# A change to a kernel

A Trainium2 kernel in raw Bass. Each change is traced through the code before it is run; then its result is given, and at the end why.

## The inputs

From the reference program:

~~~python
D_MODEL = 1024
BATCH = 1
SEQ = 512
DEPTH = 1
D_CONV = D_MODEL
CONV_A_WIDTH = 3
EXPAND = 2
D_INNER = EXPAND * D_MODEL
HEAD_DIM = 64
N_HEADS = D_INNER // HEAD_DIM
N_GROUPS = 4
D_STATE = 128
SSD_CONV_WIDTH = 4
CHUNK = 128
D_XBC = D_INNER + 2 * N_GROUPS * D_STATE
D_FF = 2816
FFN_CONV_WIDTH = 3
N_IN = 2 * D_MODEL + 3 * D_CONV + D_INNER + D_XBC + N_HEADS
EPS = 1e-5
DT_MIN = 1e-3
DT_MAX = 1e-1
HGRN_KDIM = 128
HGRN_VDIM = 128
HGRN_HEADS = D_MODEL // HGRN_KDIM
HGRN_WIDTH = HGRN_HEADS * HGRN_KDIM
GLA_CHUNK = 64
SG_CHUNK = 128
SG_GROUP_CH = 128
SG_GROUPS = D_MODEL // SG_GROUP_CH
SG_WIDTH = SG_GROUPS * SG_GROUP_CH
IN_SPLITS = (HGRN_WIDTH, HGRN_WIDTH, HGRN_WIDTH, HGRN_WIDTH, HGRN_WIDTH,
             SG_WIDTH, SG_WIDTH, SG_WIDTH, D_MODEL, D_MODEL)
IN_WIDTH = 5 * HGRN_WIDTH + 3 * SG_WIDTH + 2 * D_MODEL
RMS_EPS = 1e-6
LN_EPS = 1e-5
LB_FLOOR = 1e-20
_drawn_inputs = setup_inputs
def setup_inputs(seed=0):
    out = dict(first_inputs(seed))
    for name, value in second_inputs(seed + 1).items():
        if name != "x":
            out[name + "_2"] = value
    return out
def setup_inputs(seed=0):
    import zlib
    import numpy as np
    out = dict(_drawn_inputs(seed))
    spreads = {}
    factors = {'ssd_conv_b': 3.712,
     'd_skip': 7.921,
     'ssd_norm_w': 5.303,
     'norm_ffn_w': 3.828,
     'ffn_conv_b': 5.904,
     'gnorm_w_2': 4.373,
     'ln_w_2': 6.084,
     'ln_b_2': 30.778,
     'b_s_2': 2.825}
    for name, (base, spread) in spreads.items():
        noise = np.random.default_rng([zlib.crc32(name.encode()), seed]).standard_normal(out[name].shape)
        drawn = base * np.exp(spread * noise) if base else spread * noise
        out[name] = __import__('jax').numpy.asarray(drawn.astype(out[name].dtype))
    for name, factor in factors.items():
        out[name] = (out[name] * factor).astype(out[name].dtype)
    return out
~~~

## The kernel

This version passes the check below. Parts that the changes do not touch are left out, as marked.

~~~python
from contextlib import ExitStack
import numpy as np
import concourse.bass as bass
from concourse import mybir
P = 128
T = 512
D = 1024
KT = D // P
D_INNER = 2 * D
HEADS = 32
HEAD_DIM = 64
GROUPS = 4
D_STATE = 128
D_XBC = D_INNER + 2 * GROUPS * D_STATE
D_FF = 2816
FT = D_FF // P
NCH = T // P
# ... lines 18 to 24 left out
ACCS = 3
# ... lines 26 to 46 left out
for _g in range(GROUPS):
# ... lines 48 to 54 left out
def third_uses():
    out = []
    for g in range(GROUPS):
        if g >= 2:
            out += [("stat", g - 2)]
        out += [("b", g), ("cb", g)] + [("x", g, j) for j in range(4)] + [("state", g)]
    return {k: n for n, k in enumerate(out + [("stat", 2), ("stat", 3)])}
# ... lines 62 to 106 left out
        return [[q] for q in range(STEPS)]
    assert n == STEPS - 2
    return [[q] for q in range(16)] + [[16, 17], [18, 19]]
def block_steps(h):
    steps = half_steps(h)
    return [(steps[2 * c][0], steps[2 * c + 1][-1]) for c in range(len(head_blocks(h)))]
LEVELS_AT = {0: (0,), 4: (1, 2), 9: (3, 4), 14: (5, 6)}
NLEV = 7
# ... lines 115 to 120 stand in the diff
    out = [("mean",)]
    for h in range(KT):
        out += [("values", h)]
        if MIXES[h]:
            out += [("mix", MIXES[h][0])]
        out += [("keys", h, 0)]
        if h == 0:
            out += [("var",)]
# ... lines 129 to 132 left out
def fourth_uses():
    out = []
    for h in range(KT):
        if h:
            out += [("stat", h - 1)]
        out += [("mix", j) for j in MIXES[h][:1]] + [("state", h, 0)]
        out += [("state", h, 1)] + [("mix", j) for j in MIXES[h][1:]]
    out += [("stat", KT - 1)]
# ... lines 141 to 162 left out
def build(nc, x_in, wall, par_in, consts_in, masks_in, ws_in, bs_in, spill, running, out):
    ctx = ExitStack()
    with ctx:
        base = [-(-nc.sbuf_base // 64) * 64]
        def place(name, shape, dtype, at):
            return nc.alloc_sbuf_tensor_at(name, shape, dtype, offset=at)
        def fixed(name, shape, dtype):
            size = int(np.prod(shape[1:])) * (1 if dtype == U8 else 4)
            at = base[0]
            base[0] += -(-size // 64) * 64
            return place(name, shape, dtype, at)
        def sem(name):
            return ctx.enter_context(nc.semaphore(name))
        lbc = fixed("lbc", [P, 6, 2 * KT], F32)
        ring_at = base[0]
        assert ring_at % 512 == 0, ring_at
        raw = fixed("raw", [P, RAW_RING, KT, P], F32)
        w_low = place("w_low", [P, RAW_RING, KT, P], F32R, ring_at)
        w_high = fixed("w_high", [P, HI_RING, KT, P], F32R)
        x_at = base[0]
        X = fixed("X", [P, KT, T], F32)
        act_at = base[0]
        u_high = fixed("u_high", [P, KT, T], F32R)
# ... lines 186 to 192 stand in the diff
        decay_b = fixed("decay_b", [P, NCH, HEADS], F32)
        acum_at = base[0]
        ws_t = fixed("ws_t", [P, KT, P], F32)
        sums = fixed("sums", [P, T], F32)
        eps = fixed("eps", [P, 4], F32)
        w_both = fixed("w_both", [P, KT], F32)
        F = base[0] + (ring_at - base[0]) % 2048
        K = 1024
# ... lines 201 to 205 left out
        a_high = place("a_high", [P, KT, T], F32R, F + 16 * K)
        a_low = place("a_low", [P, KT, T], F32R, F + 32 * K)
        Y = place("Y", [P, 2 * KT, T], F32, F + 16 * K)
        m_high = place("m_high", [P, KT, T], F32R, F + 16 * K)
        m_low = place("m_low", [P, KT, T], F32R, F + 32 * K)
        t0 = F + 48 * K
        stage = place("stage", [P, 2, 3, T], F32, t0)
        conv_p = place("conv_p", [P, T], F32, t0 + 12 * K)
        conv_o = place("conv_o", [P, T], F32, t0 + 14 * K)
        dtw = place("dtw", [HEADS, 8, T], F32, t0 + 22 * K)
        dsmall = place("dsmall", [HEADS, 2, NCH * HEADS], F32, t0 + 38 * K)
        y_high = place("y_high", [P, 2 * KT, T], F32R, t0)
        Bc = place("Bc", [P, T], F32, t0)
        Cc = [place(f"Cc{k}", [P, T], F32, t0 + (2 + 4 * k) * K) for k in range(2)]
        CBm = [place(f"CBm{k}", [P, NCH, P], F32, t0 + (4 + 4 * k) * K) for k in range(2)]
        xdt = place("xdt", [P, NCH, T], F32, t0 + 10 * K)
        xdec = place("xdec", [P, NCH - 1, T], F32, t0 + 18 * K)
        seg = [place(f"seg{k}", [P, T], F32, t0 + at * K) for k, at in enumerate((24, 26, 56, 58))]
        cexp = [place(f"cexp{k}", [P, T], F32, t0 + at * K) for k, at in enumerate((28, 30, 60, 62))]
# ... lines 225 to 230 stand in the diff
        early_high = place("early_high", [P, KT, T], F32R, t0 + 16 * K)
        early_low = place("early_low", [P, KT, T], F32R, t0 + 32 * K)
        y_low = place("y_low", [P, 2 * KT, T], F32R, act_at)
        f_high = place("f_high", [P, FT, T], F32R, F)
        f_low = place("f_low", [P, FT, T], F32R, F + 44 * K)
        h1_raw = place("h1_raw", [P, T], F32, F + 88 * K)
        h1_conv = place("h1_conv", [P, T], F32, F + 90 * K)
        h3_raw = place("h3_raw", [P, T], F32, F + 92 * K)
        sq = place("sq", [P, 2, T], F32, F + 94 * K)
        sq_b = place("sq_b", [P, 2, T], F32, F + 98 * K)
        rs = place("rs", [P, T], F32, F + 102 * K)
        sums_b = place("sums_b", [P, T], F32, F + 104 * K)
        scaled = place("scaled", [P, 2, T], F32, F + 106 * K)
        rs_square = place("rs_square", [P, T], F32, F + 113 * K)
# ... lines 245 to 247 left out
        zone = [F]
        def here(name, shape, dtype=F32):
            at = zone[0]
            zone[0] += -(-int(np.prod(shape[1:])) * 4 // 32) * 32
            return place(name, shape, dtype, at)
        VG = here("VG", [P, KT, T])
        bh_at = zone[0]
# ... lines 255 to 257 left out
        bl_at = zone[0]
# ... lines 259 to 265 left out
        ga_at = zone[0]
# ... lines 267 to 269 left out
        Q = here("Q", [P, 2, T])
        XL = here("XL", [P, 3, 2, T])
        ln_sq = [XL[:, 2, 0], XL[:, 2, 1]]
        v_tok = here("v_tok", [P, NCH, P])
        att = here("att", [P, T])
        edge_k = place("edge_k", [P, T], F32, tok_at)
        edge_q = here("edge_q", [P, 2, NCH - 1, P])
        Sd = here("Sd", [P, 2, NCH - 1, P])
        k_tok = here("k_tok", [P, NCH - 1, P])
# ... lines 279 to 285 stand in the diff
        tots = here("tots", [P, 2, 2, NCH])
        dtot = here("dtot", [P, 2, NCH])
        ext = [sums[:], here("ext_back", [P, T + 8])]
        end = (nc.sbuf_usable_end - NPAR * 4) // 64 * 64
        assert zone[0] <= end and F + 116 * K <= end, (zone[0], F, end)
        ps = [ctx.enter_context(nc.psum_tensor(f"bank{k}", [P, T], F32)) for k in range(8)]
        side = ps[ACCS:]
        landed = [sem(f"landed{s}") for s in range(RAW_RING)]
        hi_done, lo_done, block_done = sem("hi_done"), sem("lo_done"), sem("block_done")
        acc_free = [sem(f"acc_free{s}") for s in range(ACCS)]
        s_par, s_cst, s_masks, s_out = sem("s_par"), sem("s_cst"), sem("s_masks"), sem("s_out")
        s_x = [sem(f"s_x{k}") for k in range(KT // 2)]
        vstep, astep = sem("vstep"), sem("astep")
        s_init, s_fin = sem("s_init"), sem("s_fin")
        n_sq, n_sum, n_stat, n_root, n_prod = (sem(f"norm_{k}") for k in "sq sum stat root prod".split())
        v_gelu, s_moved = sem("v_gelu"), sem("s_moved")
        n_scaled, n_high, s_split = sem("norm_scaled"), sem("norm_high"), sem("s_split")
        a_used, a_split = sem("a_used"), sem("a_split")
        d_ln, d_acum, d_exp, d_done, d_turned, d_tok = (
            sem(f"dt_{k}") for k in "ln acum exp done turned tok".split())
        c_tap, c_silu = sem("conv_tap"), sem("conv_silu")
        s3_done, s3_free, st_done, st_taken, s_scaled = (
            sem(f"ssd_{k}") for k in "third third_free state state_taken scaled".split())
# ... lines 309 to 314 stand in the diff
        s_ws, s_bs, s_spill, s_back = sem("s_ws"), sem("s_bs"), sem("s_spill"), sem("s_back")
        lb_a, lb_v = sem("lb_a"), sem("lb_v")
        v_sum, v_cent, v_sq, v_added, v_rstd = (sem(f"ln_{k}") for k in "sum cent sq added rstd".split())
        visit = sem("visit")
        mx_scaled, mx_biased, mx_split = sem("mix_scaled"), sem("mix_biased"), sem("mix_split")
        t_done, t_free, f4_done, f4_free = sem("turn_done"), sem("turn_free"), sem("fourth_done"), sem("fourth_free")
# ... lines 321 to 326 stand in the diff
        class Chain:
            def __init__(self, eng, s):
                self.eng, self.s, self.k = eng, s, 0
            def mark(self, ins):
                self.k += 1
                ins.then_inc(self.s, 1)
                return self.k
            def until(self, k):
# ... lines 335 to 345 left out
        def third_bank(use):
            return side[3 * (THIRD[use] % 2)]
        def wait_third(eng, use):
            eng.wait_ge(s3_done, THIRD[use] + 1)
            wait_for(eng, s3_free, THIRD[use])
# ... lines 351 to 376 left out
        def _(pe):
# ... lines 378 to 416 left out
            def stat(n, both=False):
                pe.wait_ge(n_sum, KT * (n + 1))
                for part, total in enumerate((sums, sums_b)[:2 if both else 1]):
                    pe.matmul(side[part][:], ones, total[:], start=True, stop=True).then_inc(n_stat, 1)
            HALF = T // 2
            def last_block():
# ... lines 423 to 425 left out
                for half, acc in enumerate((bank(key), side[2])):
# ... lines 427 to 435 left out
            def last_stat(half):
                ts_ = slice(half * HALF, half * HALF + HALF)
                for count, s, total in ((3 * KT + KT - 1, n_sum, sums), (4 * KT + half, n_sq, sq[:, (KT - 1) % 2])):
                    pe.wait_ge(s, count)
                    ins = pe.matmul(side[half][:, 0:HALF], ones, total[:, ts_], start=s is n_sum, stop=s is n_sq)
                ins.then_inc(n_stat, 1)
            def turn(use, src, chunks):
                wait_for(pe, t_free, TURN[use])
                for n, c in enumerate(chunks):
                    ins = pe.transpose(side[2][:, n * P:(n + 1) * P], src[:, c * P:(c + 1) * P], ident)
                ins.then_inc(t_done, 1)
            def sum_of(use, src):
                wait_for(pe, t_free, TURN[use])
                pe.matmul(side[2][:], ones, src, start=True, stop=True).then_inc(t_done, 1)
# ... lines 450 to 452 left out
            for _ in range(4):
                pe.matmul(side[1][:], conv_p[:, 0:P], conv_p[:], start=True, stop=True)
# ... lines 455 to 457 left out
            stat(0)
# ... lines 459 to 466 left out
            for j in range(3):
                for c in range(NCH):
                    k = j * NCH + c
                    pe.transpose(side[0][:, k * HEADS:(k + 1) * HEADS], dtw[:, j, c * P:(c + 1) * P],
                                 cst[0:HEADS, 0, 0:HEADS])
            pe.matmul(side[1][:, 0:NCH * HEADS], cst[0:HEADS, 1], dsmall[:, 1],
# ... lines 473 to 476 left out
            def third(use):
                wait_for(pe, s3_free, THIRD[use] - 1)
                return third_bank(use)
            def turn_ssd(use, src, silu):
                pe.wait_ge(c_silu, silu + 1)
                bank3 = third(use)
                for c in range(NCH):
                    ins = pe.transpose(bank3[:, c * P:(c + 1) * P], src[:, c * P:(c + 1) * P], ident)
                ins.then_inc(s3_done, 1)
            def products(g):
                pe.wait_ge(c_silu, 6 * g + 2)
                bank3 = third(("cb", g))
# ... lines 489 to 491 left out
                ins.then_inc(s3_done, 1)
            def new_states(g):
                pe.wait_ge(s_scaled, 4 * g + 4)
                pe.wait_ge(s3_free, THIRD[("b", g)] + 1)
                for c in range(NCH - 1):
                    if c == 0:
                        pe.matmul(third(("state", g))[:], Btok[:, c], xdec[:, c], start=True, stop=True).then_inc(s3_done, 1)
                    else:
                        wait_for(pe, s_ytaken, 4 * (g - 1) + 2 + c)
                        pe.matmul(side[2 * c][:], Btok[:, c], xdec[:, c], start=True, stop=True).then_inc(st_done, 1)
            def heads_y(g, j):
# ... lines 503 to 507 left out
                y = side[2 if j % 2 == 0 else 4]
                for c in range(NCH):
                    cs = slice(c * P, (c + 1) * P)
                    last = []
                    for state in (False, True)[:2 if c else 1]:
                        for e in range(2):
                            h = 2 * j + e
                            rows = slice(HEAD_DIM * e, HEAD_DIM * e + HEAD_DIM)
                            hs = slice(h * HEAD_DIM, (h + 1) * HEAD_DIM)
                            if state:
                                ins = pe.matmul(y[rows, cs], xdec[:, c - 1, hs], cexp[h % 4][:, cs], start=False, stop=True)
                            else:
                                ins = pe.matmul(y[rows, cs], xdt[:, c, hs], seg[h % 4][:, cs], start=True, stop=c == 0)
                            last = last[-1:] + [ins]
# ... lines 522 to 529 stand in the diff
                if i == 4:
                    turn_ssd(("b", g), Bc, 6 * g)
                    products(g)
                for j in {6: (0, 1), 7: (2, 3)}.get(i, ()):
                    turn_ssd(("x", g, j), Y[:, 4 * g + j], 6 * g + 2 + j)
                if i == 8:
                    new_states(g)
                if i == 20:
                    group_sum(g)
            for n, key in enumerate(SSD_ZONE):
                wblock(key, U)
                for g in range(GROUPS):
                    after(g, n - TEN * g)
            pair_blocks(("s_out", 0, 0), ("s_out", 1, 0), (y_high, y_low), y_split, 0, stop=False,
                        between=lambda: group_sum(GROUPS - 1))
# ... lines 545 to 550 left out
            pair_blocks(("up1", 0), ("up3", 0), U, s_split, KT * FFN_ROWS, between=lambda: stat(1))
# ... lines 552 to 560 left out
            pair_blocks(("v", 0), ("v", 1), U, s_split, KT * SECOND_EARLY,
                        between=lambda: stat(2, both=True))
            N = (n_high_rows, n_low_rows)
            for key in PROLOGUE[2:]:
# ... lines 565 to 568 left out
                if key == ("f", 0):
                    pe.wait_ge(v_sum, 1)
                    sum_of(("mean",), mixed[:])
            def level(h, n):
# ... lines 573 to 576 left out
                for c in range(NCH):
                    for e in range(2):
# ... lines 579 to 581 left out
                        ins = pe.matmul(side[at % 2][half * e:half * e + half, to], XL[:, at % 3, 0, keys],
                                        XL[:, at % 3, 1, to], start=True, stop=True)
                ins.then_inc(x_mm, 1)
            def state(h, d):
                wait_for(pe, f4_free, FOURTH[("state", h, d)])
                pe.wait_ge(t_free, TURN[("keys", h, d)] + 1)
                for n in range(NCH - 1):
                    c = n if d == 0 else n + 1
                    ins = pe.matmul(side[4][:, n * P:(n + 1) * P], k_tok[:, n], v_tok[:, c], start=True, stop=True)
                ins.then_inc(f4_done, 1)
# ... lines 592 to 594 left out
            def mix(j):
                pe.wait_ge(t_free, TURN[("mix", j)] + 1)
                wait_for(pe, f4_free, FOURTH[("mix", j)])
                for n in range(NCH):
                    ins = pe.matmul(side[4][:, n * P:(n + 1) * P], vt[:, n], ws_t[:, j], start=True, stop=True)
                ins.then_inc(f4_done, 1)
            def output(h):
                pe.wait_ge(x_put, NLEV * (h + 1))
                pe.wait_ge(f4_free, FOURTH[("state", h, 1)] + 1)
                pe.wait_ge(e_mul, 2 * h + 2)
                wait_for(pe, o_taken, h)
                for c in range(NCH):
                    cs = slice(c * P, (c + 1) * P)
                    o = side[3][:, cs]
                    pe.matmul(o, v_tok[:, c], att[:, cs], start=True, stop=False)
                    if c > 0:
                        ins = pe.matmul(o, Sd[:, 0, c - 1], edge_q[:, 0, c - 1], start=False, stop=c == NCH - 1)
                    if c < NCH - 1:
                        ins = pe.matmul(o, Sd[:, 1, c], edge_q[:, 1, c], start=False, stop=True)
                ins.then_inc(o_mm, 1)
# ... lines 615 to 621 stand in the diff
                if q == 1:
                    if h:
                        output_sum(h - 1)
                    wait_taken(pe, ("i", h))
                    turn(("values", h), R[:, 2], range(NCH))
                if q == 5:
                    pe.wait_ge(e_key, 2 * h + 1)
                    turn(("keys", h, 0), edge_k, range(NCH - 1))
                if q == 6 and h == 0:
                    pe.wait_ge(v_added, KT)
                    sum_of(("var",), mixed[:])
                if q == 8:
                    state(h, 0)
# ... lines 635 to 637 left out
                if q == 14:
                    state(h, 1)
# ... lines 640 to 669 left out
        def _(act):
            link = Chain(act, astep)
            def high(n):
# ... lines 673 to 676 left out
                act.activation(w_high[:, n % HI_RING], raw[:, n % RAW_RING], ACT.Copy).then_inc(hi_done, 1)
            def ahead(key):
                high(AT[key] + AHEAD)
            def evac(key, out, func=ACT.Copy, rows=P, **kw):
                wait_block(act, key)
                give(act.activation(out, bank(key)[0:rows], func, **kw), key)
            def power(out, src, stat, scale, bias):
                act.wait_ge(n_stat, stat)
                link(act.activation(out[:], src, ACT.Ln, scale=scale, bias=bias))
                act.activation(out[:], out[:], ACT.Exp, scale=-0.5).then_inc(n_root, 1)
            def cast(n, k, out):
                act.wait_ge(n_scaled, ROOTED.index(n) * KT + k + 1)
                act.activation(out[:, k], scaled[:, k % 2], ACT.Copy).then_inc(n_high, 1)
            def high_row(k, weight, out):
                act.activation(out[:, k], X[:, k], ACT.Identity, scale=weight).then_inc(n_high, 1)
            def square(n, j, x, second=None):
# ... lines 693 to 695 left out
                ins = act.activation(sq[:, j % 2], x, ACT.Square)
                if second is not None:
                    ins = act.activation(sq_b[:, j % 2], x, ACT.Square, scale=second)
                ins.then_inc(n_sq, 1)
            act.preload_act_table_set(LOG_SET)
            def first_square(k):
                act.activation(sq_first[:, k], X[:, k], ACT.Square).then_inc(n_sq, 1)
# ... lines 703 to 720 left out
            power(rs, side[0][:], 1, 1.0 / D, eps[:, 0:1])
# ... lines 722 to 773 left out
            def first_tap(g, e):
                xt = g + (2 * KT if e == 0 else 2 * KT + GROUPS) if e < 2 else 4 * g + (e - 2)
                wait_block(act, conv_key(g, e))
                if e == 0 and g:
                    act.wait_ge(s3_done, THIRD[("cb", g - 1)] + 1)
# ... lines 779 to 795 left out
            def group_square(g, j):
                act.wait_ge(y_gated, 4 * g + j + 1)
                act.activation(zs[:, j] if j else gsum[:, g], Y[:, 4 * g + j], ACT.Square).then_inc(g_sq, 1)
            def group_root(g):
                roots_table()
                wait_third(act, ("stat", g))
                act.activation(gsum[:, g], third_bank(("stat", g))[:], ACT.Ln, scale=1.0 / (D_INNER // GROUPS),
                               bias=eps[:, 0:1]).then_inc(s3_free, 1)
                act.wait_ge(s3_free, THIRD[("stat", g)] + 1)
                act.activation(gsum[:, g], gsum[:, g], ACT.Exp, scale=-0.5).then_inc(g_root, 1)
            def gate_z(g, j):
                if g:
                    if j:
                        act.wait_ge(g_sum, 3 * (g - 1) + j)
# ... lines 810 to 812 left out
                ins = act.activation(zs[:, j], bank(("ssd_z", 4 * g + j))[:], ACT.Silu)
                give(ins, ("ssd_z", 4 * g + j))
                table[0] = "silu"
            def beside(g, i):
                if i == 5:
                    wait_third(act, ("b", g))
                    if g:
                        act.wait_ge(st_done, 2 * g)
# ... lines 821 to 829 stand in the diff
                    gate_z(g, i - 8)
                    gate_z(g, i - 7)
            for n, key in enumerate(SSD_ZONE):
                ahead(key)
                own, e = n // TEN, n % TEN - 1
                if own < GROUPS and 0 <= e < 6:
                    first_tap(own, e)
                for g in range(GROUPS):
                    beside(g, n - TEN * g)
                if key[0] == "gate_s":
                    for j in {2: (0, 1), 4: (2, 3), 6: (4, 5), 7: (6,)}.get(key[1], ()):
                        if j == 0:
                            act.wait_ge(st_done, 2 * GROUPS)
                        if j == 4:
                            act.wait_ge(y_gated, 4 * GROUPS - 3)
                        if j == 5:
                            act.wait_ge(g_sum, 3 * GROUPS - 2)
# ... lines 847 to 850 left out
                if own < GROUPS and e in (1, 3, 5):
                    conv_silu(own, e - 1)
                    conv_silu(own, e)
            def cast_y(k):
                act.wait_ge(y_normed, k + 1)
                if k == 0:
                    act.wait_ge(s3_done, THIRD[("cb", GROUPS - 1)] + 1)
# ... lines 858 to 860 left out
                act.activation(y_high[:, k], Y[:, k], ACT.Copy).then_inc(y_cast, 1)
            for k in range(3):
                cast_y(k)
            group_square(GROUPS - 1, 3)
            for m, key in enumerate(S_OUT):
                if m == 1:
                    for k in range(8, 12):
                        cast_y(k)
                    group_root(GROUPS - 1)
# ... lines 870 to 889 left out
            for j in range(FT):
                ahead(("up1", j))
                if j == 0:
                    power(rs, side[0][:], 2, 1.0 / D, eps[:, 0:1])
# ... lines 894 to 910 left out
            link(act.activation(rs[:], side[0][:], ACT.Ln, scale=1.0 / D, bias=eps[:, 0:1]))
# ... lines 912 to 948 left out
            def gate_low(h, ks):
                for d, e in enumerate((ext[0], back)):
                    link.until(ks[d])
                    act.activation(e, e, ACT.Ln, scale=lbcol(5, d, h), bias=lbcol(5, d, h)).then_inc(g_low, 1)
# ... lines 953 to 967 left out
            for c, key in enumerate(PROLOGUE):
# ... lines 969 to 974 left out
                elif c > V_EARLY:
                    before = PROLOGUE[c - 1]
                    evac(before, place_of(before), ACT.Gelu_apprx_tanh if before[0] == "v" else ACT.Copy)
                def ln_square(k):
                    act.wait_ge(v_cent, k + 1)
                    wait_for(act, v_added, k - 1)
                    act.activation(ln_sq[k % 2], VG[:, k], ACT.Square).then_inc(v_sq, 1)
                if key == ("b", 0):
                    act.wait_ge(t_done, TURN[("mean",)] + 1)
                    act.activation(ln_a[:], side[2][:], ACT.Copy, scale=1.0 / D).then_inc(t_free, 1)
# ... lines 985 to 1002 left out
            def rstd_of(h):
                act.wait_ge(f4_done, FOURTH[("stat", h)] + 1)
                act.activation(mixed[:], side[4][:], ACT.Ln, scale=1.0 / (P * P), bias=eps[:, 1:2]).then_inc(f4_free, 1)
                act.wait_ge(f4_free, FOURTH[("stat", h)] + 1)
                act.activation(mixed[:], mixed[:], ACT.Exp, scale=-0.5, bias=eps[:, 3:4]).then_inc(o_rstd, 1)
# ... lines 1008 to 1029 left out
            def key_copy(h, d):
                act.wait_ge(t_done, TURN[("keys", h, d)] + 1)
                if d == 1:
                    act.wait_ge(f4_done, FOURTH[("state", h, 0)] + 1)
                elif h > 0:
                    act.wait_ge(f4_done, FOURTH[("state", h - 1, 1)] + 1)
                act.activation(k_tok[:].rearrange("p c t -> p (c t)"), side[2][:, 0:(NCH - 1) * P], ACT.Copy).then_inc(t_free, 1)
            def at_step(h, q, state):
# ... lines 1038 to 1045 left out
                if q == 2:
                    act.wait_ge(t_done, TURN[("values", h)] + 1)
                    act.activation(v_tok[:].rearrange("p c t -> p (c t)"), side[2][:], ACT.Copy).then_inc(t_free, 1)
# ... lines 1049 to 1056 left out
                if q == 7 and h == 0:
                    act.wait_ge(t_done, TURN[("var",)] + 1)
                    act.activation(ln_a[:], side[2][:], ACT.Ln, scale=1.0 / D, bias=eps[:, 2:3]).then_inc(t_free, 1)
                    act.wait_ge(t_free, TURN[("var",)] + 1)
                    act.activation(ln_a[:], ln_a[:], ACT.Exp, scale=-0.5).then_inc(v_rstd, 1)
                if q == 7 and gate:
                    state["abs"] = gate_abs(h + 1)
                if q == 8 and gate:
                    gate_soft(h + 1, state["abs"])
                if q == 9 and gate:
                    state["floor"] = gate_floor(h + 1)
                if q == 10 and gate:
                    gate_low(h + 1, state["floor"])
# ... lines 1070 to 1077 left out
                for m, j in enumerate(MIXES[h]):
# ... lines 1079 to 1081 left out
                    if q == MIX_STEPS[m]["take"]:
                        act.wait_ge(t_done, TURN[("mix", j)] + 1)
                        if j:
                            act.wait_ge(f4_done, FOURTH[("mix", j - 1)] + 1)
                        act.activation(vt[:].rearrange("p c t -> p (c t)"), side[2][:], ACT.Copy).then_inc(t_free, 1)
                if q == 16:
                    end_of_head(h)
                if q == 17:
                    level_exp(h + 1, 0)
                if q == 18:
                    level_exp(h + 1, 1)
# ... lines 1093 to 1099 stand in the diff
                return key == head_blocks(h)[7] and key in sum(VISIT[h], [])
            before = (0, PROLOGUE[-1])
            for h in range(KT):
                first = {s[0]: key for key, s in zip(head_blocks(h), block_steps(h))}
                state = {}
                for q in range(STEPS):
                    if q in first:
                        key = first[q]
# ... lines 1108 to 1111 left out
                    at_step(h, q, state)
# ... lines 1113 to 1125 left out
            for half in range(2):
# ... lines 1127 to 1129 left out
                act.activation(sq[:, (KT - 1) % 2, ts_], X2[:, KT - 1, ts_], ACT.Square).then_inc(n_sq, 1)
                act.wait_ge(n_stat, 5 + half)
                link(act.activation(rs[:, ts_], side[half][:, 0:T // 2], ACT.Ln, scale=1.0 / D, bias=eps[:, 1:2]))
                act.activation(rs[:, ts_], rs[:, ts_], ACT.Exp, scale=-0.5).then_inc(n_root, 1)
        @block.vector
        def _(dve):
            link = Chain(dve, vstep)
            tt, stt, ts, cp = dve.tensor_tensor, dve.scalar_tensor_tensor, dve.tensor_scalar, dve.tensor_copy
            def low(n):
# ... lines 1139 to 1141 left out
                tt(w_low[:, n % RAW_RING], raw[:, n % RAW_RING], w_high[:, n % HI_RING].bitcast(F32),
                   ALU.subtract).then_inc(lo_done, 1)
            def ahead(key):
                low(AT[key] + AHEAD)
            def split(value, high, lowp, done):
                link(cp(high, value))
                tt(lowp, value, high.bitcast(F32), ALU.subtract).then_inc(done, 1)
# ... lines 1149 to 1163 left out
            def finish(n, k, high, lowp):
                dve.wait_ge(n_high, n * KT + k + 1)
                tt(lowp[:, k], scaled[:, k % 2], high[:, k].bitcast(F32), ALU.subtract).then_inc(s_split, 1)
            def low_row(n, k, weight, high, lowp):
                dve.wait_ge(n_high, n * KT + k + 1)
                stt(lowp[:, k], X[:, k], weight, high[:, k].bitcast(F32), ALU.mult, ALU.subtract).then_inc(s_split, 1)
# ... lines 1170 to 1213 left out
            for j in range(KT):
# ... lines 1215 to 1221 left out
                link(tt(conv_p[:], st[:, 0], st[:, 1], ALU.mult))
                if j < LATE:
                    link(tt(conv_p[:], conv_p[:], rs_square[:], ALU.mult))
                link(causal(conv_o[:], conv_p[:], [pcol("conv_a_w", k * KT + j) for k in range(3)]))
                if j < LATE:
                    low(8 + j)
                    link(tt(conv_o[:], conv_o[:], rs[:], ALU.mult))
                else:
# ... lines 1230 to 1236 stand in the diff
                dve.wait_ge(a_used, j + 1)
                split(conv_o[:], a_high[:, j], a_low[:, j], a_split)
                dve.wait_ge(a_split, j + 1)
            ahead(("dt", 0))
            dve.wait_ge(d_ln, 2)
            dt, acum, dec = dtw[:, 0], dtw[:, 1], dtw[:, 2]
            link(stt(dt, dtw[:, 3], 0.0, dtw[:, 4], ALU.max, ALU.add))
            link(ts(dtw[:, 5], dt, dsmall[:, 0, 0:1], -1.0, ALU.mult, ALU.mult))
# ... lines 1245 to 1248 left out
            tt(dec.rearrange("h (c t) -> h c t", t=P), a4[:, :, P - 1:P].to_broadcast([HEADS, NCH, P]), a4,
               ALU.subtract).then_inc(d_acum, 1)
# ... lines 1251 to 1258 left out
            link(cp(tok[:].rearrange("p a c h -> p (a c h)"), side[0][:, 0:3 * NCH * HEADS]))
            cp(decay_b[:].rearrange("p c h -> p (c h)"), side[1][:, 0:NCH * HEADS]).then_inc(d_tok, 1)
            def bounds():
                lbr = par[:, PCOL["lower_bounds_2"]:PCOL["lower_bounds_2"] + 2 * KT]
                tt(lbc[:, 1], lbr, lbr, ALU.subtract).then_inc(lb_v, 1)
# ... lines 1264 to 1266 left out
                link(tt(lbc[:, 0], lbc[:, 1], lbc[:, 1], ALU.subtract))
                link(ts(lbc[:, 5], lbc[:, 0], -1.0, 1.0, ALU.mult, ALU.add))
                link(cp(lbc[:, 1], lbc[:, 5]))
# ... lines 1270 to 1272 left out
                link(tt(lbc[:, 3], lbc[:, 2], lbc[:, 1], ALU.subtract))
                link(tt(lbc[:, 4], lbc[:, 1], lbc[:, 2], ALU.subtract))
# ... lines 1275 to 1284 left out
            def conv(g, e):
                key = (("ssd_b", g), ("ssd_c", g))[e] if e < 2 else ("ssd_x", 4 * g + e - 2)
                xt = g + (2 * KT if e == 0 else 2 * KT + GROUPS) if e < 2 else 4 * g + (e - 2)
# ... lines 1288 to 1295 left out
            def take_x(g, j):
                wait_third(dve, ("x", g, j))
                if g:
                    dve.wait_ge(s_y, 8 * (g - 1) + 2 * j + 2)
                src = third_bank(("x", g, j))[:].rearrange("p (c h d) -> p c h d", c=NCH, d=HEAD_DIM)
                h0 = 8 * g + 2 * j
                for which, dst, n in ((2, xdec, NCH - 1), (0, xdt, NCH)):
                    ins = tt(dst[:, 0:n, j * P:(j + 1) * P].rearrange("p c (h d) -> p c h d", d=HEAD_DIM), src[:, 0:n],
                             tok[:, which, 0:n, h0:h0 + 2].rearrange("p c (h o) -> p c h o", o=1).to_broadcast([P, n, 2, HEAD_DIM]),
                             ALU.mult)
# ... lines 1306 to 1313 stand in the diff
                    link(tt(xdec[:, k].rearrange("p (h d) -> p h d", d=HEAD_DIM),
                            xdec[:, k - 1].rearrange("p (h d) -> p h d", d=HEAD_DIM),
                            decay_b[:, k, heads].rearrange("p (h o) -> p h o", o=1).to_broadcast([P, 8, HEAD_DIM]), ALU.mult))
                    tt(xdec[:, k], xdec[:, k], side[2 * k][:], ALU.add).then_inc(st_taken, 1)
                    dve.wait_ge(st_taken, 2 * g + k)
            def differences(g, h):
                n = 8 * g + h
                dve.wait_ge(s_row[n % 4], 16 * (n // 4) + 16)
                wait_for(dve, s_y, n - 3)
                for c in range(NCH):
                    cs = slice(c * P, (c + 1) * P)
                    ins = ts(seg[h % 4][:, cs], rows_of[n % 4][:, cs], tok[:, 1, c, n:n + 1], 0.0, ALU.subtract, ALU.min)
# ... lines 1326 to 1332 left out
            def take_y(g, j):
                dve.wait_ge(s_y, 8 * g + 2 * j + 2)
                y = Y[:, 4 * g + j]
                stt(y, y, pcol("d_skip", 4 * g + j), side[2 if j % 2 == 0 else 4][:], ALU.mult, ALU.add).then_inc(s_ytaken, 1)
# ... lines 1337 to 1339 left out
            def add_square(g, j):
                dve.wait_ge(g_sq, 4 * g + j + 1)
                if j > 1:
                    dve.wait_ge(g_sum, 3 * g + j - 1)
                tt(gsum[:, g], gsum[:, g], zs[:, j], ALU.add).then_inc(g_sum, 1)
            def norm_row(k):
                dve.wait_ge(g_root, k // 4 + 1)
                dve.wait_ge(y_gated, k + 1)
                stt(Y[:, k], Y[:, k], pcol("ssd_norm_w", k), gsum[:, k // 4], ALU.mult, ALU.mult).then_inc(y_normed, 1)
            def beside(g, i, turn):
# ... lines 1350 to 1356 left out
                if turn == 1:
                    if 1 <= i <= 6:
                        conv(g, i - 1)
                    if i == 5:
                        wait_third(dve, ("cb", g))
                        tt(CBm[g % 2][:], third_bank(("cb", g))[:].rearrange("p (c t) -> p c t", c=NCH),
                           cst[:, 2:3].to_broadcast([P, NCH, P]), ALU.mult).then_inc(s3_free, 1)
                        dve.wait_ge(s3_free, THIRD[("cb", g)] + 1)
                    if i == 9:
                        states(g)
                if turn == 2:
                    if i in (7, 9, 11, 13):
                        differences(g, i - 7)
                        differences(g, i - 6)
                if turn == 3:
                    if i in TAKE:
# ... lines 1373 to 1378 stand in the diff
            for n, key in enumerate(SSD_ZONE):
                for turn in range(4):
                    if turn == 1:
                        ahead(key)
                    for g in range(GROUPS):
                        beside(g, n - TEN * g, turn)
            def split_y(k):
                dve.wait_ge(y_cast, k + 1)
                tt(y_low[:, k], Y[:, k], y_high[:, k].bitcast(F32), ALU.subtract).then_inc(y_split, 1)
            last = GROUPS - 1
# ... lines 1389 to 1451 left out
            tt(rs_b[:], rs_b[:], side[1][:], ALU.mult).then_inc(n_prod, 1)
# ... lines 1453 to 1477 left out
            def gate_log(h):
                g, a = AG[:, h % 2, :, 1], AG[:, h % 2, :, 0]
                ks = []
                for d in range(2):
                    dve.wait_ge(g_soft, 2 * h + d + 1)
                    ks.append(link.mark(stt(g[:, d], R[:, d], 0.0, g[:, d], ALU.min, ALU.subtract)))
                for d in range(2):
                    link.until(ks[d])
                    tt(a[:, d], g[:, d], R[:, d], ALU.subtract).then_inc(g_log, 1)
            back = ext[1][:, 1:T + 1]
            def gate_sums(h, d):
                g, a, tot = AG[:, h % 2, :, 1], AG[:, h % 2, :, 0], tots[:, h % 2]
                e = back if d else ext[0]
                dve.wait_ge(g_low, 2 * h + d + 1)
                link(stt(e, g[:, d], lbcol(3, d, h), e, ALU.max, ALU.add))
                if d == 0:
                    link(dve.tensor_tensor_scan(g[:, 0], resets[:], e, 0.0, ALU.mult, ALU.add))
                    cp(tot[:, 0], g[:, 0, P - 1::P])
                    link(stt(a[:, 0], g[:, 0], lbcol(1, 0, h), a[:, 0], ALU.subtract, ALU.subtract))
# ... lines 1497 to 1502 left out
            def diff(h, n):
# ... lines 1504 to 1508 left out
                if 0 < n < NLEV - 1:
                    w = LEVELS[n - 1]
                    for d in range(2):
# ... lines 1512 to 1516 left out
                        ins = tt(two(x, first, step, w), a, b, ALU.subtract)
# ... lines 1518 to 1533 left out
            def put(h, n):
# ... lines 1535 to 1539 left out
                scores, attc = (t.rearrange("p (c t) -> p c t", c=NCH) for t in (side[at % 2][:], att[:]))
                if n == 0:
                    tt(attc, scores, cst[:, 3:4].to_broadcast([P, NCH, P]), ALU.mult).then_inc(x_put, 1)
                elif n < NLEV - 1:
                    dve.copy_predicated(att[:], masks[:, n - 1], side[at % 2][:]).then_inc(x_put, 1)
# ... lines 1545 to 1550 left out
            for c, key in enumerate(PROLOGUE):
# ... lines 1552 to 1554 left out
                for k in ks:
# ... lines 1556 to 1559 left out
                    if k:
                        ins = tt(mixed[:], VG[:, 0] if k == 1 else mixed[:], VG[:, k], ALU.add)
# ... lines 1562 to 1564 left out
                def add_square(k):
                    dve.wait_ge(v_sq, k + 1)
                    if k == 1:
                        tt(mixed[:], ln_sq[0], ln_sq[1], ALU.add).then_inc(v_added, 2)
                    elif k:
                        dve.wait_ge(v_added, k)
                        tt(mixed[:], mixed[:], ln_sq[k % 2], ALU.add).then_inc(v_added, 1)
# ... lines 1572 to 1577 left out
                if key == ("b", 0):
                    dve.wait_ge(t_free, TURN[("mean",)] + 1)
                    for k in range(KT):
                        tt(VG[:, k], VG[:, k], ln_a[:], ALU.subtract).then_inc(v_cent, 1)
# ... lines 1582 to 1592 left out
                    diff(0, 1)
                if key == ("u", 1):
                    pair(0, 0)
            def take_output(h):
                if h == 0:
                    dve.wait_ge(s_spill, 16 * KT // 2)
                dve.wait_ge(o_rstd, h + 1)
                dve.wait_ge(visit, h + 2)
# ... lines 1601 to 1606 stand in the diff
            def states(h, d):
                dve.wait_ge(f4_done, FOURTH[("state", h, d)] + 1)
                dve.wait_ge(e_tot, h + 1)
                order = (0, 1, 2) if d == 0 else (2, 1, 0)
                for k, n in enumerate(order):
                    st = side[4][:, n * P:(n + 1) * P]
                    if k == 0:
                        ins = cp(Sd[:, d, n], st)
                    else:
                        c = n if d == 0 else n + 1
                        ins = stt(Sd[:, d, n], Sd[:, d, order[k - 1]], dtot[:, d, c:c + 1], st, ALU.mult, ALU.add)
                    if k < 2:
                        link(ins)
# ... lines 1620 to 1625 stand in the diff
                    diff(h, n)
                for n in PUTS_AT.get(q, ()):
                    put(h, n)
                if q == 3 and h > 0:
                    take_output(h - 1)
                if q == 8 and gate:
                    gate_log(h + 1)
                if q == 9:
# ... lines 1634 to 1651 left out
                for m, j in enumerate(MIXES[h]):
# ... lines 1653 to 1660 left out
                    if q == MIX_STEPS[m]["finish"]:
                        dve.wait_ge(f4_done, FOURTH[("mix", j)] + 1)
                        if j == 0:
                            dve.wait_ge(s_bs, 16)
                        tt(mixed[:].rearrange("p (c t) -> p c t", c=NCH), side[4][:].rearrange("p (c t) -> p c t", c=NCH),
                           bs_row[:, j:j + 1].to_broadcast([P, NCH, P]), ALU.add).then_inc(f4_free, 1)
                        dve.wait_ge(f4_free, FOURTH[("mix", j)] + 1)
                        link(tt(mixed[:], mixed[:], UG[:, j], ALU.mult))
                        split(mixed[:], b_high[:, j], b_low[:, j], mx_split)
# ... lines 1670 to 1677 left out
                give(tt(VG[:, j], VG[:, j], bank(key)[:], ALU.mult), key)
            before = PROLOGUE[-1]
            for h in range(KT):
                first = {s[0]: key for key, s in zip(head_blocks(h), block_steps(h))}
                for q in range(STEPS):
                    at_step(h, q)
                    if q in first:
                        ahead(first[q])
# ... lines 1686 to 1691 stand in the diff
                key = ("pa", j)
                ahead(key)
                wait_block(dve, key)
                dve.wait_ge(visit, KT + 1 + j + 1)
                give(tt(n_tmp[:], SA[:, j], bank(key)[:], ALU.mult), key)
                wait_taken(dve, key)
                wait_taken(dve, ("pb", j))
                link(tt(n_tmp[:], n_tmp[:], VG[:, j], ALU.add))
# ... lines 1700 to 1713 left out
            for half in range(2):
                ts_ = slice(half * T // 2, half * T // 2 + T // 2)
                dve.wait_ge(n_root, 5 + half)
                for k in range(KT):
# ... lines 1718 to 1720 left out
                    if half == 0 and k == 0:
                        last_row(1, side[2])
        @block.gpsimd
        def _(pool):
# ... lines 1725 to 1746 left out
            pool.wait_ge(o_sq, KT)
# ... lines 1748 to 1751 left out
def consts():
# ... lines 1753 to 1755 left out
    return np.stack([np.eye(P), np.ones((P, P)), i[:, None] <= i[None, :], back, on], 1).astype(np.float32)
# ... lines 1757 to 1762 left out
def weight_block(w, key):
# ... lines 1764 to 1767 left out
    first = dict(conv_c=C_A, conv_v=V_A, conv_b=B_A, gate_a=GATE_A, gate_s=GATE_S, ssd_b=XBC + D_INNER,
                 ssd_c=XBC + D_INNER + GROUPS * D_STATE, ssd_x=XBC, ssd_z=Z)
# ... lines 1770 to 1823 left out
~~~

## The check

Each version is built for the chip and then run in the instruction-level simulator with its race detector on. The run must end, and the outputs must be finite and agree with the reference within bounds. A version can fail by a data race, a semaphore race, a deadlock, NaN or inf, wrong values, a read of memory that it has not written, or a refusal by the build. The simulator fills memory that was never written with NaN and refuses most reads of bytes that still belong to an earlier tile.

## Change 1, to the kernel above

~~~diff
--- before.py
+++ after.py
@@ -115,6 +115,7 @@
 DIFFS_AT = {0: (2,), 4: (3,), 6: (4,), 9: (5,), 11: (6,)}
 PAIRS_AT = {0: (1,), 2: (2,), 6: (3,), 8: (4,), 11: (5,), 13: (6,)}
 PUTS_AT = {2: (0,), 6: (1,), 7: (2,), 11: (3,), 12: (4,), 15: (5, 6)}
+UNMIXED = 5
 MIX_STEPS = (dict(scale=0, bias=2, turn=3, take=4, mix=5, finish=7),
              dict(scale=9, bias=10, turn=14, take=16, mix=16, finish=18))
 def turns():
@@ -186,7 +187,7 @@
         u_low = fixed("u_low", [P, KT, T], F32R)
         cst = fixed("cst", [P, 5, P], F32)
         ident, ones, upper = cst[:, 0], cst[:, 1], cst[:, 2]
-        identR = fixed("identR", [P, P], F32R)
+        ones_r = fixed("ones_r", [P, P], F32R)
         masks = fixed("masks", [P, len(LEVELS), T], U8)
         tok_at = base[0]
         tok = fixed("tok", [P, 3, NCH, HEADS], F32)
@@ -225,6 +226,8 @@
         zs = place("zs", [P, 4, T], F32, t0 + 32 * K)
         gsum = place("gsum", [P, GROUPS, T], F32, t0 + 40 * K)
         rows_of = [place(f"rows{k}", [P, T], F32, at) for k, at in enumerate((acum_at, acum_at + 2 * K, F + 112 * K, F + 114 * K))]
+        gsum_high = place("gsum_high", [P, T], F32R, t0 + 50 * K)
+        gsum_low = place("gsum_low", [P, T], F32R, t0 + 52 * K)
         Btok = place("Btok", [P, NCH, P], F32, t0 + 48 * K)
         sig_s = [place(f"sig_s{j}", [P, T], F32, at) for j, at in enumerate(
             [t0 + (48 + 2 * j) * K for j in range(4)] + [t0 + 32 * K, t0 + 34 * K, acum_at, acum_at + 2 * K])]
@@ -279,7 +282,9 @@
         rsum = here("rsum", [P, T // BOTTOM])
         resets = here("resets", [P, T])
         vn = here("vn", [P, T])
+        sq_high = place("sq_high", [P, T], F32R, zone[0])
         vt = here("vt", [P, NCH, P])
+        sq_low = place("sq_low", [P, T], F32R, zone[0])
         mixed = here("mixed", [P, T])
         ln_a = here("ln_a", [P, T])
         bs_row = here("bs_row", [P, KT, P])
@@ -309,6 +314,7 @@
         s_min, s_exp, s_mat, s_y, s_ytaken = (sem(f"ssd_{k}") for k in "min exp mat y ytaken".split())
         s_rows, s_row = sem("ssd_rows"), [sem(f"ssd_row{k}") for k in range(4)]
         z_done, y_gated, g_sq, g_sum, g_root = (sem(k) for k in "z_done y_gated g_sq g_sum g_root".split())
+        q_high, q_low = sem("group_high"), sem("group_low")
         y_normed, y_cast, y_split, m_split = (sem(k) for k in "y_normed y_cast y_split m_split".split())
         f_conv, f_silu, f_split = (sem(f"mlp_{k}") for k in "conv silu split".split())
         x_added, x_scaled, half_done = sem("x_added"), sem("x_scaled"), sem("half_done")
@@ -321,6 +327,7 @@
         g_soft, g_log, g_low = sem("gate_soft"), sem("gate_log"), sem("gate_low")
         x_diff, x_exp, x_pair, x_mm, x_put = (sem(f"hg_{k}") for k in "diff exp pair mm put".split())
         e_key, e_tot, e_exp, e_mul = (sem(f"edge_{k}") for k in "key tot exp mul".split())
+        o_high = sem("o_high")
         o_mm, o_sq, o_rstd, o_taken, ya_split, n_split = (
             sem(k) for k in "o_mm o_sq o_rstd o_taken ya_split n_split".split())
         block = ctx.enter_context(nc.Block())
@@ -522,8 +529,13 @@
                 for ins in last:
                     ins.then_inc(s_y, 1)
             def group_sum(g):
-                pe.wait_ge(g_sum, 3 * g + 3)
-                pe.matmul(third(("stat", g))[:], ones, gsum[:, g], start=True, stop=True).then_inc(s3_done, 1)
+                if g < GROUPS - 1:
+                    pe.wait_ge(q_low, g + 1)
+                    pe.matmul(third(("stat", g))[:], ones_r[:], gsum_high[:], start=True, stop=False)
+                    pe.matmul(third(("stat", g))[:], ones_r[:], gsum_low[:], start=False, stop=True).then_inc(s3_done, 1)
+                else:
+                    pe.wait_ge(g_sum, 3 * g + 3)
+                    pe.matmul(third(("stat", g))[:], ones, gsum[:, g], start=True, stop=True).then_inc(s3_done, 1)
             def after(g, i):
                 if i in (10, 12, 14, 16):
                     heads_y(g, (i - 10) // 2)
@@ -615,7 +627,11 @@
             def output_sum(h):
                 pe.wait_ge(o_sq, h + 1)
                 wait_for(pe, f4_free, FOURTH[("stat", h)])
-                pe.matmul(side[4][:], ones, mixed[:], start=True, stop=True).then_inc(f4_done, 1)
+                if h < UNMIXED - 1:
+                    pe.matmul(side[4][:], ones, mixed[:], start=True, stop=True).then_inc(f4_done, 1)
+                else:
+                    pe.matmul(side[4][:], ones_r[:], sq_high[:], start=True, stop=False)
+                    pe.matmul(side[4][:], ones_r[:], sq_low[:], start=False, stop=True).then_inc(f4_done, 1)
             def step(h, q):
                 for n in LEVELS_AT.get(q, ()):
                     level(h, n)
@@ -821,9 +837,15 @@
                     act.activation(Btok[:].rearrange("p c t -> p (c t)"), third_bank(("b", g))[:], ACT.Copy).then_inc(s3_free, 1)
                 if i - 1 in TAKE:
                     group_square(g, TAKE[i - 1])
+                if i == 9:
+                    wait_third(act, ("state", g))
+                    act.activation(xdec[:, 0], third_bank(("state", g))[:], ACT.Copy).then_inc(s3_free, 1)
                 if i in (9, 11, 13, 15):
                     head_exp(g, i - 9)
                     head_exp(g, i - 8)
+                if i == 19 and g < GROUPS - 1:
+                    act.wait_ge(g_sum, 3 * g + 3)
+                    act.activation(gsum_high[:], gsum[:, g], ACT.Copy).then_inc(q_high, 1)
                 if i == 21:
                     group_root(g)
                 if i in (8, 10):
@@ -1093,7 +1115,11 @@
                 if q == 19:
                     act.wait_ge(o_mm, h + 1)
                     wait_for(act, mx_split, sum(len(m) for m in MIXES[:h + 1]))
-                    act.activation(mixed[:], side[3][:], ACT.Square).then_inc(o_sq, 1)
+                    if h < UNMIXED - 1:
+                        act.activation(mixed[:], side[3][:], ACT.Square).then_inc(o_sq, 1)
+                    else:
+                        link(act.activation(mixed[:], side[3][:], ACT.Square))
+                        act.activation(sq_high[:], mixed[:], ACT.Copy).then_inc(o_high, 1)
             def late(h, key):
                 if key[0] == "ga":
                     return h < KT - 1
@@ -1230,7 +1256,7 @@
                     ahead(("conv_b", j))
                 wait_taken(dve, ("conv_b", j))
                 if j == LATE:
-                    link(cp(identR[:], ident))
+                    link(cp(ones_r[:], ones))
                     dve.wait_ge(s_masks, 16)
                     link(cp(masks[:], masks_f[:]))
                 tt(conv_o[:], conv_o[:], st[:, 2], ALU.mult).then_inc(a_used, 1)
@@ -1306,8 +1332,6 @@
                     ins.then_inc(s_scaled if which == 2 else s3_free, 1)
             def states(g):
                 heads = slice(8 * g, 8 * g + 8)
-                wait_third(dve, ("state", g))
-                cp(xdec[:, 0], third_bank(("state", g))[:]).then_inc(s3_free, 1)
                 dve.wait_ge(s3_free, THIRD[("state", g)] + 1)
                 for k in range(1, NCH - 1):
                     dve.wait_ge(st_done, 2 * g + k)
@@ -1373,6 +1397,9 @@
                         take_y(g, TAKE[i])
                     if i - 1 in TAKE and TAKE[i - 1]:
                         add_square(g, TAKE[i - 1])
+                    if i == 19 and g < GROUPS - 1:
+                        dve.wait_ge(q_high, g + 1)
+                        tt(gsum_low[:], gsum[:, g], gsum_high[:].bitcast(F32), ALU.subtract).then_inc(q_low, 1)
                     rows = {25: (0,), 27: (1,), 28: (2,), 30: (3,)} if g < 2 else {22: (0,), 23: (1,), 25: (2,), 26: (3,)}
                     for k in rows.get(i, ()):
                         norm_row(4 * g + k)
@@ -1601,6 +1628,9 @@
                 y = Ya[:, h]
                 link(stt(y, side[3][:], pcol("gnorm_w_2", 0), mixed[:], ALU.mult, ALU.mult))
                 tt(y, y, R[:, 3] if h < KT - 1 else Q[:, 0], ALU.mult).then_inc(o_taken, 1)
+            def low_squares(h):
+                dve.wait_ge(o_high, h - UNMIXED + 2)
+                tt(sq_low[:], mixed[:], sq_high[:].bitcast(F32), ALU.subtract).then_inc(o_sq, 1)
             def split_output(h):
                 dve.wait_ge(o_taken, h + 1)
                 split(Ya[:, h], ya_high[:, h], ya_low[:, h], ya_split)
@@ -1620,6 +1650,8 @@
                 ins.then_inc(f4_free, 1)
             def at_step(h, q):
                 gate = h + 1 < KT
+                if q == 1 and h >= UNMIXED:
+                    low_squares(h - 1)
                 for n in PAIRS_AT.get(q, ()):
                     pair(h, n)
                 for n in DIFFS_AT.get(q, ()):
@@ -1686,6 +1718,7 @@
                         if before[0] == "pb":
                             take_b(before)
                         before = first[q]
+            low_squares(KT - 1)
             take_output(KT - 1)
             split_output(KT - 1)
             for j in range(KT):
~~~

### Trace

1. The hunks, in order.
 - `UNMIXED = 5`, a constant.
 - `identR` becomes `ones_r`, same size.
 - `gsum_high` and `gsum_low` are placed at t0+50K and t0+52K, 2K each.
 - `sq_high` is placed where `vt` starts, `sq_low` where `mixed` starts.
 - New semaphores `q_high`, `q_low`, `o_high`.
 - `group_sum` uses two F32R matmuls for g<3, and `output_sum` does so for h>=4.
 - Scalar: `xdec[:, 0]` copy at i==9, `gsum_high` at i==19, `sq_high` at q==19.
 - Vector: `ones_r` filled at j==LATE, state copy removed, `gsum_low` at i==19, `low_squares` at q==1 and after the loop.

2. `ones_r`: `link(cp(ones_r[:], ones))` runs in the conv phase, in the line that filled `identR` from the same `cst` load. The first reader is `group_sum(0)` at n=20 of the SSD zone, behind `q_low`, which the Vector queue raises later. The value 1.0 survives F32R rounding. No printed line still names `identR`.

3. Do `gsum_high` and `gsum_low` overlap something live? `Btok` is NCH*P*4 = 2048 bytes, t0+48K to 50K. `gsum` ends at t0+48K, and `seg[2]` starts at t0+56K. `sq_b` (F+98K = t0+50K) serves the third norm, much later. `sig_s[1]` and `sig_s[2]` do sit on these bytes. With ten blocks per group, `gate_s` starts at n=40 and `sig_s[1]` is written at n=42. Scalar ran `group_root(2)` at n=41, whose `wait_third` needs `s3_done` from the second matmul of stat 2. That matmul follows both readers. g=3 keeps the old path, so nothing writes these buffers afterwards. Closed.

4. Group split, g=0. Scalar waits `g_sum` >= 3, writes `gsum_high`, `q_high`=1. Vector waits 1, writes `gsum_low`, `q_low`=1. PE waits 1 and issues start=True/stop=False, then start=False/stop=True into one bank, with one `s3_done`. For g=1 the rewrite of `gsum_high` at n=29 follows `group_root(0)` at n=21, which waited for PE. Vector's rewrite follows `q_high`=2. g=2 repeats this with `g_sum` 9 and both counts 3. `group_root(g)` overwrites `gsum[:, g]` only after `s3_done`, so Vector's read is finished.

5. PE calls `third(("stat", g))` twice. The second call repeats a satisfied wait and returns the same bank. The high and low parts go through ones with FP32 accumulation, so precision stays near the old sum.

6. State copy. Scalar runs `wait_third(act, ("state", g))`: `s3_done` >= THIRD+1 and `s3_free` >= THIRD. The first covers PE's read of `xdec[:, 0]` for c=0, and PE itself had waited `s_scaled` >= 4g+4, after Vector's `take_x` writes. So WAR and WAW are ordered. Vector keeps `dve.wait_ge(s3_free, THIRD[("state", g)] + 1)` before reading `xdec[:, 0]`; for g=0 THIRD is 6 and it waits for 7. The removed wait and increment both moved to Scalar, so the count is unchanged. PE's next writer of that bank waits on `s3_free`. Scalar may read PSUM and write SBUF.

7. Could the move close a cycle? At n=10g+19 Scalar handles beside(g,19) first and waits `g_sum` >= 3g+3, then beside(g+1,9) with the state copy. Vector at that n runs `states(g+1)` in turn 1, and any `add_square` in turn 3. If `add_square(g,3)` fell at i==19, Vector would wait in turn 1 for Scalar, which waits for turn 3: a deadlock. It falls at TAKE's last key plus one. `TAKE` is in a left-out line. Printed spacing: `heads_y` for j=0..3 at i=10,12,14,16, and `differences` at i=11 already waits for heads of j=0. The post-loop `group_square(GROUPS - 1, 3)` means the last key is at least 17, with i reaching 17 at n=47. `new_states(g+1)` at i=18 needs take 3, and Vector's `states` at i=19 turn 1 needs that product, so the key is at most 18. Key 17 gives add at 18, high at 19, PE at 20, the spacing of the new lines. Key 18 would hang. The printed lines do not settle it; the one-step spacing favours 17.

8. With key 17, Scalar at n=9 waits for PE's c=0 product, issued after block n=8. PE needs `take_x` from Vector, which precedes `states`, and no Scalar work of step 9. No cycle.

9. Aliasing of squares. `sq_low` is exactly `mixed`: `tt(sq_low[:], mixed[:], sq_high...)` is in place, element by element, one start address. Nothing reads the full `mixed` afterwards; `rstd_of` overwrites it after `f4_done`. `sq_high` is `vt`: Scalar waits `mx_split` for all mixes through head h. `MIXES` is left out; the name `UNMIXED = 5` says none start at head 5 or later, so at h=4 the wait is 8 and every `vt` reader on PE is done.

10. Counts. `low_squares(h)` waits `o_high` >= h-3: h=4 gives 1, h=6 gives 3, h=7 gives 4, matching Scalar's increments at h=4..7. `o_sq` gets 4 from Scalar (h=0..3), then 5..8 from Vector; PE waits h+1 and Pool waits 8. The handover is ordered, because h=4's increment follows Scalar's `o_high`, issued after its fourth. Calls run at h=5,6,7 with h-1, then `low_squares(KT - 1)`.

11. Rewrites at h=5: Scalar's `mixed` write follows `o_mm`, and PE's `output` waited `o_taken` 5, after Vector read `mixed`. PE's reads of `sq_high` and `sq_low` ended before `rstd_of(4)`. The added Scalar square is linked before its Copy reads `mixed`, as a same-engine read after write needs.

12. Does PE at q==1 hang on Vector at q==1? `low_squares` stands first in `at_step`, needing only Scalar's q==19 of the previous head, which needs PE's `output(h-1)`. Vector's q==0 work has no PE dependency on `output_sum`. After the loop, `low_squares(7)` precedes `take_output(7)`, which needs its sum.

13. Weighing: operands are legal, counts match, lifetimes close. The riskiest new access is Scalar's write of `xdec[:, 0]`, closed by `wait_third(act, ("state", g))` and Vector's remaining wait. The residual risk is the step order in step 7. The forecast is a pass.

Verdict before the run: it passes the check (chance of passing: 84 in 100).

### Result

The version passed the check. It also gave the right result on a Trainium2 chip.

## Why change 1 passed

A near version failed with a data race:

~~~text
RaceCondition: Single-core race (core 0)
READ(sums_62) without proper synchronization with prior op WRITE(sums_62) which is Activation instruction #554, but this READ is only synchronized with Activation instructions through #552.
Prior Instruction I-11118 : ACT Activation wait:S[gate_log]>=1 out=[dt.float32@sums_62_set:[[512, 128], [1, 512]]] in=[dt.float32@AG_139_set+512:[[4096, 128], [1, 512]], dt.float32@lbc_49_set+64:[[96, 128], [1, 1]], 1, 0] func=ActivationFunctionType.Abs  update:S[astep]++1
[cut]
~~~

From that version to this one:

~~~diff
--- before.py
+++ after.py
@@ -315,5 +315,5 @@
         s_rows, s_row = sem("ssd_rows"), [sem(f"ssd_row{k}") for k in range(4)]
         z_done, y_gated, g_sq, g_sum, g_root = (sem(k) for k in "z_done y_gated g_sq g_sum g_root".split())
-        g_high, g_low = sem("g_high"), sem("g_low")
+        q_high, q_low = sem("group_high"), sem("group_low")
         y_normed, y_cast, y_split, m_split = (sem(k) for k in "y_normed y_cast y_split m_split".split())
         f_conv, f_silu, f_split = (sem(f"mlp_{k}") for k in "conv silu split".split())
@@ -531,5 +531,5 @@
             def group_sum(g):
                 if g < GROUPS - 1:
-                    pe.wait_ge(g_low, g + 1)
+                    pe.wait_ge(q_low, g + 1)
                     pe.matmul(third(("stat", g))[:], ones_r[:], gsum_high[:], start=True, stop=False)
                     pe.matmul(third(("stat", g))[:], ones_r[:], gsum_low[:], start=False, stop=True).then_inc(s3_done, 1)
@@ -846,5 +846,5 @@
                 if i == 19 and g < GROUPS - 1:
                     act.wait_ge(g_sum, 3 * g + 3)
-                    act.activation(gsum_high[:], gsum[:, g], ACT.Copy).then_inc(g_high, 1)
+                    act.activation(gsum_high[:], gsum[:, g], ACT.Copy).then_inc(q_high, 1)
                 if i == 21:
                     group_root(g)
@@ -1399,6 +1399,6 @@
                         add_square(g, TAKE[i - 1])
                     if i == 19 and g < GROUPS - 1:
-                        dve.wait_ge(g_high, g + 1)
-                        tt(gsum_low[:], gsum[:, g], gsum_high[:].bitcast(F32), ALU.subtract).then_inc(g_low, 1)
+                        dve.wait_ge(q_high, g + 1)
+                        tt(gsum_low[:], gsum[:, g], gsum_high[:].bitcast(F32), ALU.subtract).then_inc(q_low, 1)
                     rows = {25: (0,), 27: (1,), 28: (2,), 30: (3,)} if g < 2 else {22: (0,), 23: (1,), 25: (2,), 26: (3,)}
                     for k in rows.get(i, ()):
~~~

The easiest place to break was the naming of the two new group semaphores. `build` later runs `g_soft, g_log, g_low = sem("gate_soft"), sem("gate_log"), sem("gate_low")`. The near version had bound `g_high, g_low = sem("g_high"), sem("g_low")` before it, so that line rebound `g_low`. By Python's rule, the group code and the gate code then used one semaphore, `gate_low`.

The three `gsum_low` subtractions (g = 0, 1, 2) raised it to 3 before the gates began. `gate_sums(0, 0)` waits only for `dve.wait_ge(g_low, 2 * h + d + 1)`, that is 1, which was already met. Vector could then read `ext[0]`, which is `sums`, before Scalar had finished it. The message fits: a READ of `sums_62` not ordered after the Abs activation I-11118, which writes it and follows `gate_log`. The message does not print the reader, so `gate_sums` is the likely one.

Here `q_high, q_low = sem("group_high"), sem("group_low")` share no printed name with the gates, so the gate wait counts only `gate_low` increments by the Ln activations.

The other risks close too. `wait_third(act, ("state", g))` guards the moved copy, `o_high` and `o_sq` order the split squares, and PE's `q_low` wait orders both parts of the group sum.

The trace in hindsight. The forecast rested on steps 4, 6, 10 and 11, whose counts recompute: `q_high` and `q_low` reach 3, THIRD of state 0 is 6, and `o_sq` reaches 8. No step compared the new semaphore names with the ones bound later, and that was the near version's fault; the riskiest access named in step 13 was another one.

Step 7 left open a last `TAKE` key of 17 or 18, since `TAKE` is left out. Key 18 would hang, so the pass rules it out. Step 9 guessed from the name `UNMIXED` that no mixes come at head 5 or later; `MIXES` is left out, and the pass agrees with the guess. Step 3's position of `gate_s` relies on `SSD_ZONE`, also left out.

To carry over. When a change adds semaphores as local names in one long `build` function, check each new name against every later assignment there, because a rebound name merges two counts and lets a later wait pass early.
